# A change to a kernel

A Trainium2 kernel in raw Bass. Each change is traced through the code before it is run; then its result is given, and at the end why.

## The inputs

From the reference program:

~~~python
D_MODEL = 1024
BATCH = 1
SEQ = 512
DEPTH = 2
DEC_BATCH = 8
DEC_SEQ = 16
PAST_LEN = 256
CHUNK = 64
EPS = 1e-6
N_EVEN = (DEPTH + 1) // 2
N_ODD = DEPTH // 2
A_HEADS = 4
A_DK = 128
A_DV = 128
A_KW = A_HEADS * A_DK
A_VW = A_HEADS * A_DV
B_HEADS = 4
B_DK = 128
B_DV = 128
B_KW = B_HEADS * B_DK
B_VW = B_HEADS * B_DV
ROPE_BASE = 10000.0
IN0_WIDTH = 2 * A_KW + 2 * A_VW + 2 * B_KW + 2 * B_VW
MIX_WIDTH = A_VW + B_VW
C_HEADS = 4
C_INNER = 2 * D_MODEL
C_DH = C_INNER // C_HEADS
C_CONV = 4
C_BLOCK = 4
C_NBLK = C_INNER // C_BLOCK
D_FF = -(-8 * D_MODEL // (3 * 256)) * 256
kernel_name = 'hybrid_hgrn2_retnet_mlstm_stream_step'
_drawn_inputs = setup_inputs
def setup_inputs(seed: int = 0) -> dict:
    key = jax.random.key(seed)
    ks = iter(jax.random.split(key, 48))
    f32 = jnp.float32
    nrm = lambda shape, scale: scale * jax.random.normal(next(ks), shape, f32)
    gain = lambda shape: 1.0 + 0.05 * jax.random.normal(next(ks), shape, f32)
    return {
        'x_prompt': nrm((BATCH, SEQ, D_MODEL), 1.0),
        'x_sample': nrm((DEC_BATCH, DEC_SEQ, D_MODEL), 1.0),
        'state_hgrn': nrm((N_EVEN, DEC_BATCH, A_HEADS, A_DK, A_DV), 0.5),
        'state_ret': nrm((N_EVEN, DEC_BATCH, B_HEADS, B_DK, B_DV), 0.5),
        'state_mlstm_c': nrm((N_ODD, DEC_BATCH, C_HEADS, C_DH, C_DH), 0.1),
        'state_mlstm_n': nrm((N_ODD, DEC_BATCH, C_HEADS, C_DH), 0.1),
        'state_mlstm_m': nrm((N_ODD, DEC_BATCH, C_HEADS), 1.0),
        'state_conv': nrm((N_ODD, DEC_BATCH, C_CONV - 1, C_INNER), 1.0),
        'norm_mix': gain((DEPTH, D_MODEL)),
        'norm_ffn': gain((DEPTH, D_MODEL)),
        'norm_final': gain((D_MODEL,)),
        'w_in0': nrm((N_EVEN, D_MODEL, IN0_WIDTH), D_MODEL ** -0.5),
        'lb_logits': nrm((N_EVEN + 1, A_KW), 0.5),
        'hgrn_norm': gain((N_EVEN, A_DV)),
        'ret_norm': gain((N_EVEN, B_DV)),
        'w_out0': nrm((N_EVEN, MIX_WIDTH, D_MODEL), MIX_WIDTH ** -0.5),
        'w_up1': nrm((N_ODD, D_MODEL, 2 * C_INNER), D_MODEL ** -0.5),
        'conv_w': nrm((N_ODD, C_CONV, C_INNER), C_CONV ** -0.5),
        'conv_b': nrm((N_ODD, C_INNER), 0.02),
        'w_q1': nrm((N_ODD, C_NBLK, C_BLOCK, C_BLOCK), C_BLOCK ** -0.5),
        'w_k1': nrm((N_ODD, C_NBLK, C_BLOCK, C_BLOCK), C_BLOCK ** -0.5),
        'w_v1': nrm((N_ODD, C_NBLK, C_BLOCK, C_BLOCK), C_BLOCK ** -0.5),
        'w_ig': nrm((N_ODD, 3 * C_INNER, C_HEADS), (3 * C_INNER) ** -0.5),
        'b_ig': nrm((N_ODD, C_HEADS), 0.1),
        'w_fg': nrm((N_ODD, 3 * C_INNER, C_HEADS), (3 * C_INNER) ** -0.5),
        'b_fg': jnp.linspace(3.0, 6.0, C_HEADS, dtype=f32)[None, :] + nrm((N_ODD, C_HEADS), 0.1),
        'mlstm_norm': gain((N_ODD, C_DH)),
        'mlstm_skip': gain((N_ODD, C_INNER)),
        'w_down1': nrm((N_ODD, C_INNER, D_MODEL), C_INNER ** -0.5),
        'w_ffn_gate': nrm((DEPTH, D_MODEL, D_FF), D_MODEL ** -0.5),
        'w_ffn_up': nrm((DEPTH, D_MODEL, D_FF), D_MODEL ** -0.5),
        'w_ffn_down': nrm((DEPTH, D_FF, D_MODEL), D_FF ** -0.5),
    }
def setup_inputs(seed=0):
    import zlib
    import numpy as np
    out = dict(_drawn_inputs(seed))
    spreads = {}
    factors = {'mlstm_norm': 2.968, 'mlstm_skip': 4.634}
    for name, (base, spread) in spreads.items():
        noise = np.random.default_rng([zlib.crc32(name.encode()), seed]).standard_normal(out[name].shape)
        drawn = base * np.exp(spread * noise) if base else spread * noise
        out[name] = __import__('jax').numpy.asarray(drawn.astype(out[name].dtype))
    for name, factor in factors.items():
        out[name] = (out[name] * factor).astype(out[name].dtype)
    return out
~~~

## The kernel

This version passes the check below. Parts that the changes do not touch are left out, as marked.

~~~python
from contextlib import ExitStack
import concourse.bass as bass
from concourse import mybir
F32 = mybir.dt.float32
F32R = mybir.dt.float32r
U8 = mybir.dt.uint8
ACT = mybir.ActivationFunctionType
ALU = mybir.AluOpType
P = 128
D = 1024
SEQ, NB, TS = 512, 8, 16
NP = SEQ // P
# ... lines 13 to 28 left out
LEVELS = (1, 2, 4, 8, 16, 32, 64)
# ... lines 30 to 44 left out
CON = {}
_at = 0
for _name, _n in (("ones", 128), ("eps", 1), ("ident", 128), ("perm", 128), ("reset", T), ("ind", 8), ("tail", 8),
                  ("glast", 8), ("bd", 128), ("caus", 256), ("sel", 512)):
    CON[_name] = _at
    _at += _n
N_CON = _at
class Steps:
    def __init__(self, sem, names, base=0):
        self.sem, self.names, self.n, self.base = sem, {x: i + 1 for i, x in enumerate(names)}, len(names), base
    def at(self, name, r=0):
        return r * self.n + self.base + self.names[name]
    def rounds(self, r):
        return r * self.n + self.base
def trunk(nc, io):
    ctx = ExitStack()
    with ctx:
        sem = lambda name: ctx.enter_context(nc.semaphore(name))
        top = [16512]
        def sb(name, shape, dt=F32, at=None):
            n = mybir.dt.size(dt)
            for x in shape[1:]:
                n *= x
            n = (n + 31) // 32 * 32
            if at is None:
                off = top[0]
                top[0] += n
            else:
                off = at[0]
                at[0] += n
            assert top[0] <= 229312, (name, top[0])
            return nc.alloc_sbuf_tensor_at(name, shape, dt, offset=off)
# ... lines 77 to 88 left out
        con = sb("con", [P, N_CON])
        at_m = top[0]
        masks = sb("masks", [P, len(LEVELS), P], U8)
        eps = con[:, CON["eps"]:CON["eps"] + 1]
        ident = con[:, CON["ident"]:CON["ident"] + P]
        ones = con[:, CON["ones"]:CON["ones"] + P]
        perm = con[:, CON["perm"]:CON["perm"] + P]
        reset = con[:, CON["reset"]:CON["reset"] + T]
        at_r = top[0]
        a0, r0 = [at_a], [at_r]
# ... lines 99 to 101 left out
        ga = {x: sb(f"a_{x}", [P, T], at=a0) for x in ("f", "k", "b", "eb", "q", "kh", "att")}
# ... lines 103 to 108 left out
        bst = sb("bst", [P, P], at=a0)
        ast = sb("ast", [P, P], at=a0)
        mid = [sb(f"mid{t}", [P, P], at=a0) for t in range(NP - 1)]
        lbt = sb("lbt", [P, 5, H], at=a0)
        assert a0[0] <= at_a + 2 * 16 * T * 4, a0[0] - at_a
        gb = {x: sb(f"b_{x}", [P, T], at=r0) for x in ("q", "k", "t", "kt", "vt")}
        ga["kt"] = sb("a_kt", [P, T], at=r0)
        ga["vt"] = sb("a_vt", [P, T], at=r0)
# ... lines 117 to 122 stand in the diff
        nacc = sb("nacc", [P, T], at=n0)
        rstd = sb("rstd", [P, T], at=n0)
        ntmp = [sb(f"ntmp{s}", [P, T], at=n0) for s in range(4)]
        ffg = ntmp[0:2]
        ffs = [sb(f"ffs{s}", [P, T], at=n0) for s in range(2)]
        fft = [sb(f"fft{s}", [P, T], at=n0) for s in range(2)]
        yt = ntmp + ffs + fft
        psd = [ctx.enter_context(nc.psum_tensor(f"psd{s}", [P, 2, 512], F32)) for s in range(2)]
        psm = ctx.enter_context(nc.psum_tensor("psm", [P, 4, 512], F32))
# ... lines 132 to 147 left out
        def pe_dense(pe, n, g, hi, lo, k0=0, nk=8, first=True, last=True, ready=None, between=None,
# ... lines 149 to 155 left out
            for k in ks:
# ... lines 157 to 164 left out
                st, en = first and k == ks[0], last and not more and k == ks[-1]
                pe.matmul(o0, wh, x0, start=st, stop=False)
                pe.matmul(o1, wh, x1, start=st, stop=False)
# ... lines 168 to 177 left out
        class Norm:
# ... lines 179 to 217 left out
            def low_raw(self, v, k):
# ... lines 219 to 221 left out
                one = lambda x: x[:, bass.ds(k, 1), :].rearrange("p a c -> p (a c)")
                v.scalar_tensor_tensor(one(self.raw[1]), one(xT), par[:, bass.ds(self.gain + k, 1)],
# ... lines 224 to 227 left out
            def add(self, v, k, s):
# ... lines 229 to 232 left out
                v.tensor_tensor(nacc[:], nacc[:], sq[s][:], ALU.add).then_inc(self.acc_done, 1)
            def vec(self, v):
                if self.own_sum:
                    self.begin(v)
                    for k in range(KD):
                        self.add(v, k, k % 2)
# ... lines 239 to 302 left out
        raw3 = xh, xl
        norm3 = Norm("n3", PAR["ffn"] + 8, G_N3, U_FF1, lambda k: left(G_DN1 + k), raw=raw3)
        normf = Norm("nf", PAR["final"], G_NF, None, lambda k: left(G_NF - 8 + k), final=True)
        NL = len(LEVELS)
        z_done = Steps(sem("z_done"), ["aq", "af", "ai", "ag", "bq", "bk", "bv", "bg"])
        lv = [("p", l) for l in range(NL + 1)]
        aV = Steps(sem("aV"), ["f", "k", "b", "q", "dk0", "dk1", "kh"]
                   + [x for l in range(NL) for x in ((("d1", l), ("d0", l)))][:2] + [("cp", 0)]
                   + [x for l in range(NL) for x in (
                       [("qk1", l), ("qk0", l)] + ([("d1", l + 1), ("d0", l + 1)] if l + 1 < NL else []) + [("cp", l + 1)])]
                   + ["S0", "S1", "S2", "S3", "vm", "Sd", "Sa0", "Sa1", "u0", "u1", "mixg", "mixn"])
        aS = Steps(sem("aS"), ["ln", "eb", "ek"] + [("g", l) for l in range(NL)] + ["vt", "kt", "sq", "lnr", "r"])
        aP = Steps(sem("aP"), [("p", l) for l in range(NL + 1)] + ["vt", "kt", "st", "o", "s0", "s1", "oS", "n"])
        bV = Steps(sem("bV"), ["tq", "sq", "q", "tk", "sk", "k", "d0", "d1", "qh0", "qh1",
                   "S0", "S1", "S2", "S3", "vm", "Sa0", "Sa1", "u0", "u1", "mixn", "mixg"])
        bS = Steps(sem("bS"), ["vt", "kt0", "kt1", "sq", "lnr", "r"])
        bP = Steps(sem("bP"), ["pq", "pk", "vt", "kt", "att", "st", "o", "s0", "s1", "oS", "n"])
        a_in = sem("a_in")
        b_in = sem("b_in")
        a_out = sem("a_out")
        b_out = sem("b_out")
        lb_done = sem("lb_done")
        lb_act = sem("lb_act")
        cp_turn = sem("cp_turn")
        bank = [psm[:, i, :] for i in range(4)]
        def tt(i):
            return slice(i * P, (i + 1) * P)
        def a_pe_level(pe, h, l):
            if l == 0:
# ... lines 332 to 340 left out
            for t in range(tiles):
                lhs = ga["k"][:, tt(t)] if l == 0 else qk[(l - 1) % 2][:, tt(t)]
                rhs = zq[:, tt(t)] if l == 0 else lhs
                o = b0[:, tt(t)] if t < NP else b1[:, 0:P]
                mm = pe.matmul(o, lhs, rhs, start=True, stop=True)
            mm.then_inc(aP.sem, 1)
        def pe_turn(pe, src, b0, b1, done):
            for t in range(NP + 1):
                o = b0[:, tt(t)] if t < NP else b1[:, 0:P]
                mm = pe.transpose(o, src[:, tt(t)], ident)
            mm.then_inc(done, 1)
        def pe_states(pe, h, g, PS, VS, kt_at, SS, att, q):
            pe.wait_ge(SS.sem, SS.at(kt_at, h))
            for t in range(NP):
                mm = pe.matmul(bank[2 + t % 2][:, tt(t // 2)], g["kt"][:, tt(t)], g["vt"][:, tt(t)], start=True,
                               stop=True)
            mm.then_inc(PS.sem, 1)
            for t in range(NP):
                pe.matmul(bank[0][:, tt(t)], g["vt"][:, tt(t)], att[:, tt(t)], start=(t == 0), stop=False,
                          skip_group_check=True)
            for t in range(1, NP):
                pe.wait_ge(VS.sem, VS.at(f"S{t - 1}", h))
                mm = pe.matmul(bank[0][:, tt(t)], mid[t - 1][:], q[:, tt(t)], start=False, stop=(t == NP - 1),
                               skip_group_check=True)
            mm.then_inc(PS.sem, 1)
        def pe_sample(pe, h, g, PS, VS, smp, s_in, att, q):
# ... lines 367 to 374 stand in the diff
                          skip_group_check=True)
            mm = pe.matmul(bank[1][:, 0:P], g["vt"][:, tt(NP)], att[:, tt(NP)], start=False, stop=True,
                           skip_group_check=True)
            mm.then_inc(PS.sem, 1)
        def pe_headnorm(pe, h, PS, SS, src):
            pe.wait_ge(SS.sem, SS.at("sq", h))
            pe.matmul(bank[2][:, 0:HT], ones, src[:, 0:HT], start=True, stop=True)
            pe.matmul(bank[3][:, 0:HT], ones, src[:, HT:T], start=True, stop=True).then_inc(PS.sem, 1)
        def a_pe_turns(pe, h):
            pe.wait_ge(aV.sem, aV.at(("cp", NL - 1), h))
            pe_turn(pe, zi, bank[0], bank[1], aP.sem)
            pe.wait_ge(aV.sem, aV.at(("cp", NL), h))
            pe_turn(pe, ga["kh"], bank[2], bank[3], aP.sem)
        def a_pe_head(pe, h):
            pe_states(pe, h, ga, aP, aV, "kt", aS, ga["att"], ga["q"])
        def a_pe_tail(pe, h):
            pe.wait_ge(aV.sem, aV.at("S3", h))
            pe_sample(pe, h, ga, aP, aV, asmp, a_in, ga["att"], ga["q"])
        def a_pe_norm(pe, h):
            pe_headnorm(pe, h, aP, aS, ga["kh"])
        def b_pe_rot(pe, h):
            pe.wait_ge(z_done.sem, z_done.at("bk", h))
            pe.matmul(bank[0][:, 0:HT], perm, zbq[:, 0:HT], start=True, stop=True)
            pe.matmul(bank[1][:, 0:HT], perm, zbq[:, HT:T], start=True, stop=True).then_inc(bP.sem, 1)
            pe.wait_ge(aS.sem, aS.at("lnr", h))
            pe.matmul(bank[2][:, 0:HT], perm, zbk[:, 0:HT], start=True, stop=True)
            pe.matmul(bank[3][:, 0:HT], perm, zbk[:, HT:T], start=True, stop=True).then_inc(bP.sem, 1)
        def b_pe_turns(pe, h):
            pe.wait_ge(z_done.sem, z_done.at("bv", h))
            pe.wait_ge(bV.sem, bV.at("sq", h))
            pe_turn(pe, zbv, bank[0], bank[1], bP.sem)
        def b_pe_turn_k(pe, h):
            pe.wait_ge(bV.sem, bV.at("k", h))
            pe_turn(pe, gb["k"], bank[2], bank[3], bP.sem)
        def b_pe_scores(pe, h):
            pe.wait_ge(bS.sem, bS.at("vt", h))
            for t in range(NP + 1):
                o = bank[0][:, tt(t)] if t < NP else bank[1][:, 0:P]
                mm = pe.matmul(o, gb["k"][:, tt(t)], gb["q"][:, tt(t)], start=True, stop=True)
            mm.then_inc(bP.sem, 1)
        def b_pe_states(pe, h):
            pe.wait_ge(bV.sem, bV.at("qh1", h))
            pe_states(pe, h, gb, bP, bV, "kt1", bS, gb["t"], gb["q"])
        def b_pe_tail(pe, h):
            pe.wait_ge(bV.sem, bV.at("S3", h))
            pe_sample(pe, h, gb, bP, bV, bsmp, b_in, gb["t"], gb["q"])
        def b_pe_norm(pe, h):
            pe_headnorm(pe, h, bP, bS, gb["k"])
# ... lines 423 to 426 left out
        def a_vec_gates(v, h):
            lbh, omh = lbt[:, 3, bass.ds(h, 1)], lbt[:, 4, bass.ds(h, 1)]
            v.wait_ge(z_done.sem, z_done.at("af", h))
            v.tensor_scalar(ga["f"][:], zf[:], omh, lbh, ALU.mult, ALU.add).then_inc(aV.sem, 1)
            v.wait_ge(aV.sem, aV.at("f", h))
            v.tensor_scalar(ga["k"][:], ga["f"][:], -1.0, 1.0, ALU.mult, ALU.add).then_inc(aV.sem, 1)
            v.wait_ge(aS.sem, aS.at("ln", h))
            v.tensor_tensor_scan(ga["b"][:], reset, ga["f"][:], 0.0, ALU.mult, ALU.add).then_inc(aV.sem, 1)
            v.wait_ge(aS.sem, aS.at("eb", h))
            v.tensor_tensor(ga["q"][:], zq[:], ga["eb"][:], ALU.mult).then_inc(aV.sem, 1)
            for lo, n, w in ((0, NP, P), (SEQ, NB, TS)):
                b = seqs(ga["b"], lo, n, w)
                v.tensor_tensor(seqs(ga["kh"], lo, n, w), b[:, :, w - 1:w].broadcast_to([P, n, w]), b,
# ... lines 440 to 444 left out
        def a_vec_diff(v, h, l):
# ... lines 446 to 449 left out
            mid = b[:, :, 0, m - 1:m].broadcast_to([P, n, m])
# ... lines 451 to 454 left out
        def a_vec_qk(v, h, l):
# ... lines 456 to 459 left out
            if l >= 2:
                v.wait_ge(aP.sem, aP.at(("p", l - 1), h))
            v.tensor_tensor(o[:, :, 1, :], four(zq)[:, :, 1, :], g[:, :, 1, :], ALU.mult).then_inc(aV.sem, 1)
            v.tensor_tensor(o[:, :, 0, :], four(ga["k"])[:, :, 0, :], g[:, :, 0, :], ALU.mult).then_inc(aV.sem, 1)
        def a_vec_take(v, h, l):
            b0, b1 = 2 * (l % 2), 2 * (l % 2) + 1
            att = ga["att"]
            v.wait_ge(aP.sem, aP.at(("p", l), h))
            if l == 0:
                v.tensor_tensor(seqs(att, 0, NP, P), bank[b0].rearrange("p (n w) -> p n w", w=P),
                                ident.unsqueeze(1).broadcast_to([P, NP, P]), ALU.mult)
                v.tensor_tensor(att[:, SEQ:T], bank[b1][:, 0:P], ident, ALU.mult).then_inc(aV.sem, 1)
# ... lines 472 to 475 left out
            if LEVELS[l - 1] < TS:
                v.copy_predicated(att[:, SEQ:T], mk, bank[b1][:, 0:P])
            v.copy_predicated(seqs(att, 0, NP, P), mk.unsqueeze(1).broadcast_to([P, NP, P]),
# ... lines 479 to 483 left out
        def a_vec_levels(v, h):
            a_vec_take(v, h, 1)
            for l in range(1, NL):
                a_vec_qk(v, h, l)
                if l + 1 < NL:
                    a_vec_diff(v, h, l + 1)
                a_vec_take(v, h, l + 1)
        def vec_prompt_states(v, h, PS, VS, S, out, decay):
            v.wait_ge(PS.sem, PS.at("st", h))
            for t in range(NP):
                src = bank[2 + t % 2][:, tt(t // 2)]
                if t == 0:
                    v.tensor_copy(mid[0][:], src).then_inc(VS.sem, 1)
                    continue
                v.wait_ge(VS.sem, VS.at(f"S{t - 1}", h))
                if t == NP - 1 and (not isinstance(h, int) or h):
                    v.wait_ge(out, 16 * (2 * h))
# ... lines 501 to 510 stand in the diff
            vec_mask_v(v, h, ga, aV, aS)
            if beside is not None:
                beside()
            v.wait_ge(aP.sem, aP.at("oS", h))
            dec = seqs(ga["eb"], SEQ, NB, TS)[:, :, TS - 1:TS].broadcast_to([P, NB, P])
# ... lines 516 to 523 stand in the diff
            v.wait_ge(aV.sem, aV.at("u1", h))
            v.tensor_scalar(mix[:, bass.ds(h, 1), :].rearrange("p a c -> p (a c)"), ga["att"][:],
                            par[:, PAR["hgrn"]:PAR["hgrn"] + 1], None, ALU.mult).then_inc(aV.sem, 1)
            v.wait_ge(aS.sem, aS.at("r", h))
            v.wait_ge(aV.sem, aV.at("mixg", h))
            m = mix[:, bass.ds(h, 1), :].rearrange("p a c -> p (a c)")
            v.tensor_tensor(m, m, ga["kh"][:], ALU.mult).then_inc(aV.sem, 1)
        def b_vec_rot(v, h):
            for z, o, b0, st in ((zbq, gb["q"], 0, ("tq", "sq", "pq")), (zbk, gb["k"], 2, ("tk", "sk", "pk"))):
# ... lines 533 to 535 left out
                v.wait_ge(bP.sem, bP.at(st[2], h))
                v.tensor_tensor(two(gb["t"][:]), psm[:, b0:b0 + 2, 0:HT], two(sin[:]), ALU.mult).then_inc(bV.sem, 1)
                v.wait_ge(bV.sem, bV.at(st[1], h))
                v.tensor_tensor(o[:], o[:], gb["t"][:], ALU.add).then_inc(bV.sem, 1)
                v.wait_ge(bV.sem, bV.at("q" if b0 == 0 else "k", h))
        def b_vec_scores(v, h):
            v.wait_ge(bP.sem, bP.at("att", h))
            v.wait_ge(b_in, 16 * 3 * (h + 1))
            v.tensor_tensor(seqs(gb["t"], 0, NP, P), bank[0].rearrange("p (n w) -> p n w", w=P),
                            dret[:, 0:1, :].broadcast_to([P, NP, P]), ALU.mult).then_inc(bV.sem, 1)
            v.tensor_tensor(gb["t"][:, SEQ:T], bank[1][:, 0:P], dret[:, 1, :], ALU.mult).then_inc(bV.sem, 1)
            v.tensor_tensor(seqs(gb["q"], 0, NP, P), seqs(gb["q"], 0, NP, P),
                            win[:, 0:1, :].broadcast_to([P, NP, P]), ALU.mult).then_inc(bV.sem, 1)
            v.tensor_tensor(gb["q"][:, SEQ:T], gb["q"][:, SEQ:T], win[:, 1, :], ALU.mult).then_inc(bV.sem, 1)
        def b_vec_states(v, h):
            vec_prompt_states(v, h, bP, bV, bst, b_out,
                              lambda t: con[:, bass.ds(CON["glast"] + 2 * h, 1)])
# ... lines 553 to 560 stand in the diff
        def b_vec_mix(v, h):
            v.wait_ge(bS.sem, bS.at("sq", h))
            v.wait_ge(z_done.sem, z_done.at("bg", h))
            v.scalar_tensor_tensor(gb["t"][:], gb["t"][:], par[:, PAR["ret"]:PAR["ret"] + 1], zbg[:], ALU.mult,
                                   ALU.mult).then_inc(bV.sem, 1)
            v.wait_ge(bV.sem, bV.at("mixn", h))
            v.wait_ge(bS.sem, bS.at("r", h))
            v.tensor_tensor(mix[:, bass.ds(h + 4, 1), :].rearrange("p a c -> p (a c)"), gb["t"][:], gb["k"][:],
                            ALU.mult).then_inc(bV.sem, 1)
        def in0_evac(a, h, j):
# ... lines 571 to 574 left out
            if again:
                user = {"aq": (aV, ("qk1", NL - 1)), "af": (aV, "f"), "ai": (aP, "vt"), "ag": (aV, "u1"),
                        "bq": (bV, "k"), "bk": (bV, "k"), "bv": (bP, "vt"), "bg": (bV, "mixg")}[name]
                a.wait_ge(user[0].sem, user[0].at(user[1], h - 1))
                if name == "bk":
                    a.wait_ge(bP.sem, bP.at("pk", h - 1))
                if name == "bq":
                    a.wait_ge(bP.sem, bP.at("pq", h - 1))
                if name == "aq":
                    a.wait_ge(aP.sem, aP.at(("p", 0), h - 1))
# ... lines 585 to 603 left out
        def act_turned(a, h, dst, b0, PS, SS, name, scales=(1.0, 1.0), steps=1):
            a.wait_ge(PS.sem, PS.at(name, h))
# ... lines 606 to 609 left out
        def a_act_turns(a, h):
            act_turned(a, h, ga["vt"], 0, aP, aS, "vt")
            act_turned(a, h, ga["kt"], 2, aP, aS, "kt")
        def act_headnorm(a, h, PS, VS, SS, src, buf):
            a.wait_ge(VS.sem, VS.at("u1", h))
            a.activation(buf[:], src[:], ACT.Square).then_inc(SS.sem, 1)
            ln_exp_set(a)
            a.wait_ge(PS.sem, PS.at("n", h))
# ... lines 618 to 620 left out
        def a_act_norm(a, h):
            act_headnorm(a, h, aP, aV, aS, ga["att"], ga["kh"])
        def b_act_turns(a, h):
            act_turned(a, h, gb["vt"], 0, bP, bS, "vt")
            tail = lambda i: con[:, bass.ds(CON["tail"] + 2 * h + i, 1)]
            act_turned(a, h, gb["kt"], 2, bP, bS, "kt", (tail(0), tail(1)), 2)
        def b_act_norm(a, h):
            act_headnorm(a, h, bP, bV, bS, gb["t"], gb["k"])
# ... lines 629 to 689 left out
        NOFF = NP * (NP - 1) // 2
        att = sb("att", [P, T + NOFF * P], at=r3)
# ... lines 692 to 709 left out
        class MLstm:
            def __init__(self):
# ... lines 712 to 721 left out
                self.gP = Steps(sem("m_gP"), ["gate", "sel", "a"])
                self.gS = Steps(sem("m_gS"), ["pre", "abs", "exp", "ln", "E", "W", "a"])
                self.gV = Steps(sem("m_gV"), ["f", "i", "lf", "b", "i2", "l2", "lm", "ix", "lx", "m", "M", "a",
                                              "w0", "w1", "w2", "mo0", "mo1", "cpo", "cso"])
                kts, units = range(KH), range(NB)
                self.P = Steps(sem("m_P"), [(x, k) for k in kts for x in ("qk", "v", "tk")]
# ... lines 728 to 732 left out
                self.V = Steps(sem("m_V"), [(x, k) for k in kts for x in ("v", "x")]
                               + [("qh", 0), ("qh", 1)] + [("ex", t) for t in tiles5]
                               + [("qh", 2), "wl0", "wl1", "att", ("qh", 3), "dec0", "dec1", "w2", "w3", "w4"]
# ... lines 736 to 739 left out
                self.S = Steps(sem("m_S"), [(x, k) for k in kts for x in ("k", "x", "q", "tk")]
# ... lines 741 to 743 left out
                self.G = Steps(sem("m_G"), [("h", k) for k in range(1, KH)] + [("s", k) for k in range(1, KH)] + ["sD"])
                self.PT = Steps(sem("m_PT"), ["tok", "sumS", "varS"])
                self.VT = Steps(sem("m_VT"), [("ln", k) for k in kts] + [("sk", 0), ("sk", 1), "xcS", ("sk", 2), ("sk", 3)]
                                + [("lnS", k) for k in kts] + [("skS", k) for k in kts])
                self.ST = Steps(sem("m_ST"), ["numS", "sqS", "lnvS", "rsS"] + [("hi", k) for k in kts] + ["hiS"])
                self.GT = Steps(sem("m_GT"), [("z", k) for k in kts] + [("lo", k) for k in kts] + ["zS", "loS"])
                self.B = sem("m_B")
                self.X = sem("m_X")
# ... lines 752 to 762 left out
            def evac_x(self, a, i, s):
                g = G_UP1 + Z_RAW + s
                a.wait_ge(pe_unit, U_UP1 + Z_RAW + 2 * i + s + 1)
                dst = xp[:, bass.ds(2 * i + s, 1), :].rearrange("p a c -> p (a c)")
# ... lines 767 to 808 left out
            def act(self, a):
# ... lines 810 to 862 left out
                a.activation(t1[:], t1[:], ACT.Ln, bias=con[0:H, CON["ones"]:CON["ones"] + 1]).then_inc(S_.sem, 1)
# ... lines 864 to 902 left out
                link(v.tensor_reduce(odd[:], con[:, CON["ind"]:CON["ind"] + NB].rearrange("p (j o) -> p o j", o=2),
                                     mybir.AxisListType.X, ALU.add))
# ... lines 905 to 907 left out
                link(v.tensor_copy(n_smp[:, 1:1 + NB], con[:, CON["ind"]:CON["ind"] + NB]))
# ... lines 909 to 918 left out
            def vec(self, v):
# ... lines 920 to 944 left out
                st = lambda r: r[:, SEQ:T].rearrange("p (b c) -> p b c", c=TS)
# ... lines 946 to 949 left out
                v.tensor_scalar(fgr[:], pM[0][0:H, 0:T], gsm[:, 1:2], None, ALU.add).then_inc(V_.sem, 1)
                v.tensor_scalar(igr[:], pM[1][0:H, 0:T], gsm[:, 0:1], None, ALU.add).then_inc(V_.sem, 1)
# ... lines 952 to 954 left out
                v.tensor_tensor_scan(bro[:], reset[0:H, :], fgr[:], 0.0, ALU.mult, ALU.add).then_inc(V_.sem, 1)
                v.tensor_copy(i2[:], igr[:]).then_inc(V_.sem, 1)
                v.tensor_copy(l2[:], fgr[:]).then_inc(V_.sem, 1)
                v.tensor_tensor(mo[:, 0:NB].unsqueeze(2), first(fgr), m0, ALU.add).then_inc(V_.sem, 1)
                v.wait_ge(V_.sem, V_.at("lm"))
                v.tensor_tensor(first(i2), first(i2), mo[:, 0:NB].unsqueeze(2), ALU.max).then_inc(V_.sem, 1)
                v.memset(first(l2), NEVER).then_inc(V_.sem, 1)
                v.wait_ge(V_.sem, V_.at("lx"))
                v.tensor_tensor_scan(mro[:], l2[:], i2[:], 0.0, ALU.add, ALU.max).then_inc(V_.sem, 1)
# ... lines 964 to 972 left out
                v.tensor_tensor(st(rowW), st(rowM), m0.broadcast_to([H, NB, TS]), ALU.add).then_inc(V_.sem, 1)
                v.tensor_copy(mo[:, 0:1], mro[:, SEQ - 1:SEQ]).then_inc(V_.sem, 1)
                v.tensor_copy(mo[:, 1:1 + NB].unsqueeze(2), st(mro)[:, :, TS - 1:TS]).then_inc(V_.sem, 1)
# ... lines 976 to 1051 left out
            def pe_tokens(self, pe, h, k, between=None):
# ... lines 1053 to 1059 left out
                if k == 0:
                    pe.wait_ge(self.X, h + 1)
# ... lines 1062 to 1070 left out
                pe.transpose(bank[3][:, tt(0)], kT[:, k, tt(NP)], ident).then_inc(P_.sem, 1)
# ... lines 1072 to 1082 left out
            def pe_tail_var(self, pe, h):
# ... lines 1084 to 1086 left out
                pe.matmul(bank[2][:, P:2 * P], ones, att[:, SEQ:T], start=False, stop=True).then_inc(self.PT.sem, 1)
# ... lines 1088 to 1109 left out
            def pe_head(self, pe, h):
# ... lines 1111 to 1144 left out
                for f in range(KH):
                    for c in range(NP):
                        pe.matmul(U[f][:, tt(c)], vtok[:, c, tt(f)], att[:, tt(c)], start=(c == 0), stop=(c == 0),
                                  skip_group_check=True)
# ... lines 1149 to 1157 left out
                for c in range(NP - 1):
                    mm = pe.matmul(B[0][:, P * (c + 1):SEQ], ones, part[c], start=False, stop=(c == NP - 2),
                                   skip_group_check=True)
# ... lines 1161 to 1179 left out
            def pe_normalisers(self, pe, h):
                P_, V_, S_ = self.P, self.V, self.S
                for c in range(NP):
                    mm = pe.matmul(bank[1][GW * c:GW * (c + 1), :], n_one, ktok[:, c, :], start=True, stop=c > 0,
                                   skip_group_check=True)
# ... lines 1185 to 1206 left out
            def blocks(self, pool, h, k):
# ... lines 1208 to 1210 left out
                for j in range(3):
                    w = wqkv[:, j, KH * h + k:KH * h + k + 1, :]
                    pool.tensor_tensor(blk[k % 2][:, j, :].rearrange("p (b o) -> p b o", o=4),
                                       con[:, CON["bd"]:CON["bd"] + P].rearrange("p (b o) -> p b o", o=4),
                                       w.broadcast_to([P, P // 4, 4]), ALU.mult).then_inc(self.B, 1)
            def vec_head(self, v, h):
                P_, V_, S_, T_ = self.P, self.V, self.S, self.VT
                for k in range(KH):
                    v.wait_ge(P_.sem, P_.at(("v", k), h))
                    v.tensor_copy(vtok[:, 0:NP, tt(k)], B[2].rearrange("p (t c) -> p t c", c=P)).then_inc(V_.sem, 1)
# ... lines 1221 to 1241 left out
                v.tensor_copy(wl[:, 0:NP].unsqueeze(2), seqs(att, 0, NP, P)[:, :, P - 1:P]).then_inc(V_.sem, 1)
# ... lines 1243 to 1246 left out
                v.tensor_tensor(att[:, 0:T], att[:, 0:T], pD[0][:, 0:T], ALU.mult).then_inc(V_.sem, 1)
# ... lines 1248 to 1265 left out
                for u in range(NB):
                    self.vec_beside(v, h, u)
                    o, k = self.unit(u)
                    for j in range(KH):
                        v.wait_ge(P_.sem, P_.at(("su", u, j), h))
                        C, b = Cs[HOME[h][u]][:, j, :], NP + 2 * j + o
                        v.scalar_tensor_tensor(C, C, dec[:, b:b + 1], U[j], ALU.mult, ALU.add).then_inc(V_.sem, 1)
            def vec_beside(self, v, h, u):
                P_, V_, S_ = self.P, self.V, self.S
                ns = nS[:, h, :, :]
                if u == 0:
                    v.tensor_tensor(rt[:].rearrange("p k (b c) -> p k b c", c=TS),
                                    qT[:, :, SEQ:T].rearrange("p k (b c) -> p k b c", c=TS),
                                    ns.unsqueeze(3).broadcast_to([P, KH, NB, TS]), ALU.mult).then_inc(V_.sem, 1)
# ... lines 1280 to 1282 left out
                elif u == 1:
                    v.wait_ge(S_.sem, S_.at("dnS", h))
                    both = bank[0][:, P:P + NW * KH].rearrange("p (k b) -> p k b", b=NW)
                    v.tensor_copy(nP[:, h, :].unsqueeze(2), both[:, :, 0:1]).then_inc(V_.sem, 1)
# ... lines 1287 to 1292 left out
                elif u == 3:
                    v.wait_ge(P_.sem, P_.at("sum", h))
                    for k in range(KH):
                        hk = hb[:, KH * h + k, 0:SEQ]
                        v.scalar_tensor_tensor(hk, B[0], -1.0 / DH, hk, ALU.mult, ALU.add).then_inc(V_.sem, 1)
# ... lines 1298 to 1303 left out
            def vec_skip(self, v, h, ks):
                for k in ks:
                    ft = KH * h + k
                    v.wait_ge(self.VT.sem, self.VT.at(("ln", k), h))
                    v.scalar_tensor_tensor(xc[:, ft, 0:SEQ], xc[:, ft, 0:SEQ], par[:, PAR["skip"] + ft:PAR["skip"] + ft + 1],
                                           hb[:, ft, 0:SEQ], ALU.mult, ALU.add).then_inc(self.VT.sem, 1)
            def vec_center_s(self, v, h):
                hs = hb[:, KH * h:KH * (h + 1), SEQ:T]
                v.wait_ge(self.PT.sem, self.PT.at("sumS", h))
                v.scalar_tensor_tensor(hs, bank[2][:, 0:P].unsqueeze(1).broadcast_to([P, KH, P]), -1.0 / DH, hs, ALU.mult,
                                       ALU.add).then_inc(self.VT.sem, 1)
            def vec_skip_s(self, v, h):
# ... lines 1316 to 1320 left out
                for k in range(KH):
                    ft = KH * h + k
                    v.wait_ge(self.VT.sem, self.VT.at(("lnS", k), h))
                    v.scalar_tensor_tensor(xc[:, ft, SEQ:T], xc[:, ft, SEQ:T], par[:, PAR["skip"] + ft:PAR["skip"] + ft + 1],
                                           hb[:, ft, SEQ:T], ALU.mult, ALU.add).then_inc(self.VT.sem, 1)
# ... lines 1326 to 1340 left out
            def act_streams(self, a, h):
                x = xp[:, KH * h:KH * (h + 1), NCONV - 1 + SEQ:XW].rearrange("p k (b c) -> p k b c", c=XS)
                a.activation(xs[:].rearrange("p k (b c) -> p k b c", c=TS), x[:, :, :, NCONV - 1:XS], ACT.Copy)\
                    .then_inc(self.X, 1)
            def act_head(self, a, h):
# ... lines 1346 to 1366 left out
                a.activation(att[:, 0:T], att[:, 0:T], ACT.Exp).then_inc(S_.sem, 1)
# ... lines 1368 to 1387 left out
                a.activation(att[:, 0:SEQ], B[0], ACT.Abs).then_inc(S_.sem, 1)
# ... lines 1389 to 1395 left out
                a.activation(att[:, SEQ:T], bank[0][:, 0:P], ACT.Abs).then_inc(S_.sem, 1)
# ... lines 1397 to 1402 left out
                for c0, c1 in ((0, SEQ), (SEQ, T)):
                    a.activation(att[:, c0:c1], att[:, c0:c1], ACT.Square, scale=DSCALE).then_inc(S_.sem, 1)
# ... lines 1405 to 1416 left out
                a.wait_ge(P_.sem, P_.at("R", h))
# ... lines 1418 to 1452 left out
            def pool_head(self, pool, h):
# ... lines 1454 to 1477 left out
                for k in range(1, KH):
# ... lines 1479 to 1481 left out
                    pool.tensor_tensor(one, one, kT[:, k, 0:SEQ], ALU.add).then_inc(G_.sem, 1)
                pool.wait_ge(G_.sem, G_.at(("s", KH - 1), h))
                pool.wait_ge(S_.sem, S_.at("D", h))
                pool.tensor_tensor(one, one, att[:, 0:SEQ], ALU.add).then_inc(G_.sem, 1)
# ... lines 1486 to 1605 left out
        def vec_residual(v, units, g0, norm=None):
            if norm is not None:
                norm.begin(v)
            def tile(i, s):
                v.wait_ge(pe_unit, units[0] + units[1] * (2 * i + s + 1))
                x = xT[:, bass.ds(2 * i + s, 1), :].rearrange("p a (c d) -> p (a c) d", c=2)
                v.tensor_tensor(x, x, psd[(g0 + s) % 2][:, :, 0:HT], ALU.add).then_inc(evac[(g0 + s) % 2], 1)
# ... lines 1613 to 1627 left out
        class FeedForward:
# ... lines 1629 to 1638 left out
            def act(self, a):
                for f, before, u, g in self.parts():
                    with a.Fori(0, f // 2) as i:
                        for s in range(2):
# ... lines 1643 to 1648 left out
                            a.activation(self.h[0][:, bass.ds(2 * i + s, 1), :].rearrange("p a c -> p (a c)"), fft[s][:],
                                         ACT.Copy).then_inc(self.hi, 1)
            def vec(self, v):
                v.wait_ge(self.norm.std_done, 2)
                for f, before, u, g in self.parts():
                    with v.Fori(0, f // 2) as i:
                        for s in range(2):
# ... lines 1656 to 1666 left out
                            one = lambda x: x[:, bass.ds(2 * i + s, 1), :].rearrange("p a c -> p (a c)")
# ... lines 1668 to 1686 left out
        def _(sp):
# ... lines 1688 to 1690 left out
            first = CON["ident"]
            sp.dma_start(con[:, 0:first], io["con"][:, 0:first]).then_inc(con_in, 16)
# ... lines 1693 to 1697 left out
            sp.dma_start(con[:, first:], io["con"][:, first:]).then_inc(con_all, 16)
            def stream(u0, u1, shift=0):
                with sp.Fori(u0 // 2, u1 // 2) as i:
                    for s in range(2):
                        sp.wait_ge(w_split, 2 * i + s - 1)
                        sp.dma_start(wraw[s][:], io["w"][bass.ds(2 * i + s + shift, 1)].rearrange("a p k c -> p (a k) c"))\
# ... lines 1704 to 1741 left out
        def _(a):
            def load_head(h):
# ... lines 1744 to 1746 left out
                a.dma_start(asmp[:], io["st_hgrn"][bass.ds(h, 1)].rearrange("a p b v -> p (a b) v")).then_inc(a_in, 16)
                a.dma_start(bsmp[:], io["st_ret"][bass.ds(h, 1)].rearrange("a p b v -> p (a b) v")).then_inc(b_in, 16)
                a.dma_start(dret[:], io["dret"][bass.ds(h, 1)].rearrange("a p b v -> p (a b) v")).then_inc(b_in, 16)
                a.dma_start(win[:], io["win"][bass.ds(h, 1)].rearrange("a p b v -> p (a b) v")).then_inc(b_in, 16)
            def store_a(h):
                a.wait_ge(aV.sem, aV.at("Sa1", h))
                a.dma_start(io["hgrn_p"][bass.ds(h, 1)].rearrange("a p v -> p (a v)"), ast[:]).then_inc(a_out, 16)
                a.dma_start(io["hgrn_s"][bass.ds(h, 1)].rearrange("a p b v -> p (a b) v"), asmp[:]).then_inc(a_out, 16)
            def store_b(h):
                a.wait_ge(bV.sem, bV.at("Sa1", h))
                a.dma_start(io["ret_p"][bass.ds(h, 1)].rearrange("a p v -> p (a v)"), bst[:]).then_inc(b_out, 16)
                a.dma_start(io["ret_s"][bass.ds(h, 1)].rearrange("a p b v -> p (a b) v"), bsmp[:]).then_inc(b_out, 16)
            a.wait_ge(con_in, 16 * 2)
            norm0.act(a)
            for r in range(2):
                a.wait_ge(lb_done, 2)
# ... lines 1763 to 1765 left out
            a.dma_start(vmask[:, 0:NL, :], io["masks"]).then_inc(tab_in, 16)
# ... lines 1767 to 1826 left out
        def _(v):
# ... lines 1828 to 1830 left out
            v.tensor_tensor(lbt[:, 0, :], lg[:, 0, :], lg[:, 1, :], ALU.max).then_inc(lb_done, 1)
            v.wait_ge(lb_done, 1)
            v.tensor_tensor(lbt[:, 1:3, :], lg, lbt[:, 0:1, :].broadcast_to([P, 2, H]), ALU.subtract)\
                .then_inc(lb_done, 1)
            v.wait_ge(lb_act, 2)
            v.tensor_tensor(lbt[:, 0, :], lbt[:, 1, :], lbt[:, 2, :], ALU.add).then_inc(lb_done, 1)
            v.wait_ge(lb_done, 3)
            v.reciprocal(lbt[:, 0, :], lbt[:, 0, :]).then_inc(lb_done, 1)
            v.wait_ge(lb_done, 4)
            v.tensor_tensor(lbt[:, 3, :], lbt[:, 1, :], lbt[:, 0, :], ALU.mult).then_inc(lb_done, 1)
            v.wait_ge(lb_done, 5)
            v.tensor_scalar(lbt[:, 4, :], lbt[:, 3, :], -1.0, 1.0, ALU.mult, ALU.add).then_inc(lb_done, 1)
            v.wait_ge(lb_done, 6)
# ... lines 1844 to 1850 stand in the diff
                    b_vec_rot(v, h - 1)
                    b_vec_scores(v, h - 1)
                    b_vec_states(v, h - 1)
                    vec_mask_v(v, h - 1, gb, bV, bS)
                a_vec_gates(v, h)
                a_vec_diff(v, h, 0)
                if prev:
                    b_vec_tail(v, h - 1)
                a_vec_first_level(v, h)
# ... lines 1860 to 1887 left out
            for k in range(KD):
# ... lines 1889 to 1891 left out
                v.tensor_tensor(x, x, psd[(G_DN1 + k) % 2][:, :, 0:HT], ALU.add).then_inc(evac[(G_DN1 + k) % 2], 1)
                norm3.low_raw(v, k)
                norm3.add(v, k, k % 2)
# ... lines 1895 to 1984 left out
def _constants():
    import numpy as np
    f = np.float32
    con = np.zeros((P, N_CON), f)
    con[:, CON["ident"]:CON["ident"] + P] = np.eye(P)
    con[:, CON["ones"]:CON["ones"] + P] = 1
# ... lines 1991 to 1995 left out
    con[:, CON["perm"]:CON["perm"] + P] = perm
# ... lines 1997 to 1999 left out
    con[:, CON["reset"]:CON["reset"] + T] = ~start
    con[:, CON["ind"]:CON["ind"] + NB] = np.arange(P)[:, None] // TS == np.arange(NB)
    lg = np.log1p(-np.exp2(-5.0 - np.arange(H)))
    i = np.arange(P)
    for h in range(H):
        con[:, CON["tail"] + 2 * h] = np.exp(lg[h] * (P - 1 - i))
        con[:, CON["tail"] + 2 * h + 1] = np.exp(lg[h] * (TS - 1 - i % TS))
        con[:, CON["glast"] + 2 * h] = np.exp(lg[h] * P)
        con[:, CON["glast"] + 2 * h + 1] = np.exp(lg[h] * TS)
    con[:, CON["eps"]] = EPS
    con[:, CON["bd"]:CON["bd"] + P] = i[:, None] // 4 == i // 4
    s, j = i[:, None], i[None, :]
    same = s // TS == j // TS
    con[:, CON["caus"]:CON["caus"] + P] = np.where(s <= j, 0, NEVER)
    con[:, CON["caus"] + P:CON["caus"] + 2 * P] = np.where((s <= j) & same, 0, NEVER)
    for h in range(H):
        con[h, CON["sel"] + h * P:CON["sel"] + (h + 1) * P] = 1
# ... lines 2017 to 2030 left out
    return {"con": con, "masks": masks, "dret": dret, "win": win, "cos": np.cos(ang).astype(f),
# ... lines 2032 to 2034 left out
    def tiles(w, order=None):
# ... lines 2036 to 2048 left out
        out, at = [], 0
# ... lines 2050 to 2073 left out
    more = {"wgx": wgx, "wqkv": wqkv, "gsm": gsm, "st_n": st_n, "st_c": st_c, "conv": conv}
# ... lines 2075 to 2103 left out
~~~

## The check

Each version is built for the chip and then run in the instruction-level simulator with its race detector on. The run must end, and the outputs must be finite and agree with the reference within bounds. A version can fail by a data race, a semaphore race, a deadlock, NaN or inf, wrong values, a read of memory that it has not written, or a refusal by the build. The simulator fills memory that was never written with NaN and refuses most reads of bytes that still belong to an earlier tile.

## Change 1, to the kernel above

~~~diff
--- before.py
+++ after.py
@@ -117,6 +117,8 @@
         asmp = sb("asmp", [P, NB, P], at=r0)
         bsmp = sb("bsmp", [P, NB, P], at=r0)
         vmask = sb("vmask", [P, NB, P], at=r0)
+        vpar = vmask[:, 0:2, :]
+        even = sb("even", [P, 2], at=r0)
         assert r0[0] <= 229312, r0[0]
         n0 = [at_r]
         sq = [sb(f"sq{s}", [P, T], at=n0) for s in range(2)]
@@ -367,8 +369,12 @@
             pe.wait_ge(s_in, 16 * (h + 1))
             pe.wait_ge(VS.sem, VS.at("vm", h))
             for r in range(2):
-                pe.matmul(bank[2 + r], g["kt"][:, tt(NP)], vmask[:, 4 * r:4 * r + 4, :].rearrange("p b v -> p (b v)"),
-                          start=True, stop=True).then_inc(PS.sem, 1)
+                for j in (2 * r, 2 * r + 1):
+                    rows_ = slice(32 * j, 32 * (j + 1))
+                    mm = pe.matmul(bank[2 + j % 2][:, 2 * P * (j // 2):2 * P * (j // 2 + 1)], g["kt"][rows_, tt(NP)],
+                                   vpar[rows_].rearrange("p o v -> p (o v)"), start=True, stop=True,
+                                   skip_group_check=True)
+                mm.then_inc(PS.sem, 1)
             for b in range(NB):
                 c = b * TS
                 pe.matmul(bank[1][:, c:c + TS], smp[:, b, :], q[:, SEQ + c:SEQ + c + TS], start=(b == 0), stop=False,
@@ -501,10 +507,11 @@
                 dst = mid[t] if t < NP - 1 else S
                 v.scalar_tensor_tensor(dst[:], mid[t - 1][:], decay(t), src, ALU.mult, ALU.add).then_inc(VS.sem, 1)
         def vec_mask_v(v, h, g, VS, SS):
-            ind = con[:, CON["ind"]:CON["ind"] + NB]
             v.wait_ge(SS.sem, SS.at("vt", h))
-            v.tensor_tensor(vmask[:], g["vt"][:, tt(NP)].unsqueeze(1).broadcast_to([P, NB, P]),
-                            ind.unsqueeze(2).broadcast_to([P, NB, P]), ALU.mult).then_inc(VS.sem, 1)
+            v.tensor_tensor(vpar, g["vt"][:, tt(NP)].unsqueeze(1).broadcast_to([P, 2, P]),
+                            even[:].unsqueeze(2).broadcast_to([P, 2, P]), ALU.mult).then_inc(VS.sem, 1)
+        def of_bank(smp, r):
+            return smp[:].rearrange("p (g r o) v -> p r g (o v)", g=2, r=2)[:, r]
         def a_vec_states(v, h):
             vec_prompt_states(v, h, aP, aV, ast, a_out, lambda t: ga["eb"][:, t * P + P - 1:t * P + P])
         def a_vec_tail(v, h, beside=None):
@@ -516,8 +523,8 @@
             v.tensor_tensor(asmp[:], asmp[:], dec, ALU.mult).then_inc(aV.sem, 1)
             v.wait_ge(aV.sem, aV.at("Sd", h))
             for r in range(2):
-                s = asmp[:, 4 * r:4 * r + 4, :].rearrange("p b v -> p (b v)")
-                v.tensor_tensor(s, s, bank[2 + r], ALU.add).then_inc(aV.sem, 1)
+                s = of_bank(asmp, r)
+                v.tensor_tensor(s, s, bank[2 + r].rearrange("p (g c) -> p g c", g=2), ALU.add).then_inc(aV.sem, 1)
             v.wait_ge(z_done.sem, z_done.at("ag", h))
             v.tensor_tensor(ga["att"][:, 0:SEQ], bank[0], zg[:, 0:SEQ], ALU.mult).then_inc(aV.sem, 1)
             v.tensor_tensor(ga["att"][:, SEQ:T], bank[1][:, 0:P], zg[:, SEQ:T], ALU.mult).then_inc(aV.sem, 1)
@@ -553,8 +560,9 @@
         def b_vec_tail(v, h):
             v.wait_ge(bP.sem, bP.at("oS", h))
             for r in range(2):
-                s = bsmp[:, 4 * r:4 * r + 4, :].rearrange("p b v -> p (b v)")
-                v.scalar_tensor_tensor(s, s, con[:, bass.ds(CON["glast"] + 2 * h + 1, 1)], bank[2 + r], ALU.mult,
+                s = of_bank(bsmp, r)
+                v.scalar_tensor_tensor(s, s, con[:, bass.ds(CON["glast"] + 2 * h + 1, 1)],
+                                       bank[2 + r].rearrange("p (g c) -> p g c", g=2), ALU.mult,
                                        ALU.add).then_inc(bV.sem, 1)
             v.tensor_copy(gb["t"][:, 0:SEQ], bank[0]).then_inc(bV.sem, 1)
             v.tensor_copy(gb["t"][:, SEQ:T], bank[1][:, 0:P]).then_inc(bV.sem, 1)
@@ -1844,7 +1852,9 @@
             v.wait_ge(con_all, 16)
             v.wait_ge(tab_in, 16 * 3)
             v.tensor_copy(masks[:], vmask[:, 0:NL, :]).then_inc(lb_done, 1)
-            v.wait_ge(lb_done, 7)
+            v.tensor_reduce(even[:], con[:, CON["ind"]:CON["ind"] + NB].rearrange("p (j o) -> p o j", o=2),
+                            mybir.AxisListType.X, ALU.add).then_inc(lb_done, 1)
+            v.wait_ge(lb_done, 8)
             def head(h, prev):
                 if prev:
                     a_vec_tail(v, h - 1)
~~~

### Trace

1. The hunks, in order.
 - Allocation: `vpar = vmask[:, 0:2, :]` is a view of [128, 2, 128]; `even`, [128, 2] F32, takes one 32-byte slot at `r0` after `vmask`.
 - `pe_sample`: two full-array matmuls become four 32-row matmuls over banks 2 and 3, with one `PS` increment after each pair.
 - `vec_mask_v` writes `vpar` from `vt` and `even`, with one `VS` increment; `of_bank` is a new 3-D view of the sample state.
 - `a_vec_tail` and `b_vec_tail` add banks 2 and 3 through that view.
 - Setup: a `tensor_reduce` writes `even`, and the final wait on `lb_done` goes from 7 to 8.

2. Space. The printed `r0` tensors are five `gb` and two `ga` of 2560 bytes (17920) and three [128, 8, 128] of 4096 bytes (12288), in total 30208; `even` makes 30240. The overlay at the same `at_r` through `n0` has `sq` 2, `nacc`, `rstd`, `ntmp` 4, `ffs` 2 and `fft` 2, which is 12 × 2560 = 30720 bytes. On the printed lines `r0` therefore stays below the end of the other overlay. Lines 77 to 88, which allocate ahead of `at_r`, are left out, so the absolute total cannot be formed; growth is 32 bytes.

3. Who else owns those bytes? On the printed offsets `even` starts at 30208, inside `fft1` (28160 to 30720). The neighbouring `vmask` (26112 to 30208) lies under `fft` as well, so `even` has the same lifetime class as `vmask`: written at setup, used in the heads, and clobbered only when the feed-forward starts. The printed uses of `fft` are in `FeedForward`, after the heads. The first norm's `sq`, `nacc`, `rstd` and `ntmp` end at 20480. No printed writer falls between the setup and the last head.

4. The value of `even`. `ind[p, b]` is 1 where `p // 16 == b`. The view `"p (j o) -> p o j"` with o=2 gives [128, 2, 4], and reducing X sums over j. For p=0 stream 0 gives (1, 0); for p=20 stream 1 gives (0, 1); for p=127 stream 7 gives (0, 1). Output [128, 2] matches. `ind` lies after `ident` in `con`, so it comes with the second DMA, and `v.wait_ge(con_all, 16)` stands before the reduce.

5. The count of `lb_done`. Increments on the Vector queue are max 1, subtract 2, add 3, reciprocal 4, mult 5, tensor_scalar 6, `masks` copy 7, reduce 8. `wait_ge(lb_done, 8)` needs all eight. Could another waiter be misled? The printed one on ScalarE is `a.wait_ge(lb_done, 2)`, whose meaning is unchanged. The copy and the reduce are neighbours without a wait, but they share no bytes: one reads `vmask` and writes `masks`, the other reads `con` and writes `even`. The wait at 8 also covers the copy's read of `vmask` before `vpar` overwrites it.

6. `vec_mask_v`. `vpar[p, o, v] = vt[p, v] * even[p, o]`. Both broadcasts are [128, 2, 128], all in SBUF from partition 0. Reads of `vt` stay behind `SS.at("vt")`. Overwriting `vpar` for b while the PE still reads it for a: `a_vec_tail` waits for `oS`, the last of a's sample matmuls, before the later b mask is issued; the next a mask follows `b_vec_tail`, which waits for b's `oS`. Closed in both directions.

7. The four matmuls by hand.
 - r=0, j=0: rows 0:32, bank 2, columns 0:256. j=1: rows 32:64, bank 3, columns 0:256; increment `s0`.
 - r=1, j=2: rows 64:96, bank 2, columns 256:512. j=3: rows 96:128, bank 3, columns 256:512; increment `s1`.
 - `kt[rows_, 512:640]` is [32, 128] and `vpar[rows_]` is [32, 256]; K=32, M=128, N=256, 1 KiB inside one bank. Starts 0/32/64/96 agree between both operands, and the Trainium skill's TensorE page gives those as row tile positions.
 - Columns hold (o, v) for stream 2j + o; the parity mask removes the other stream of the 32 rows. All four row blocks are written, so both banks are filled.

8. Accumulate bits. j=2 has `start=True` in bank 2 after j=0 filled its left half. The PSUM page states that only the bits are cleared, not data, and nothing accumulates later onto j=0's columns. The left half survives. Increments per head stay two, so `aP` and `bP` need no renumbering.

9. Can the PE collide with itself? j=0 and j=2 write bank 2 from different row tiles, with no wait between; j=1 and j=3 do the same in bank 3. The same page says that different row tiles may not access one bank at the same time and that software must keep them apart. Alternating banks separates neighbours only. On the chip this is an open hazard. For the check, both instructions are on one in-order queue and write disjoint columns, so no two bytes are touched twice. Whether the race detector treats row tiles as concurrent is not shown; this stays a possible B.

10. Readers of the half-filled banks. Before, `s0` meant that bank 2 was complete; now it means only the left halves. Does a printed wait use `s0`? The tails wait on `oS`, which follows both pairs. Writers into banks 2 and 3 stay behind `VS.at("S3")`, the last read of the prompt states. Closed.

11. The addition. `"p (g r o) v -> p r g (o v)"` with g=r=2 leaves o=2: b = 4g + 2r + o. Bank r, columns 256g + 128o + v, holds j = 2g + r, stream 4g + 2r + o. They agree; for example stream 5 is g=1, r=0, o=1, bank 2 columns 384:512. The view [128, 2, 256] has strides 512 and 1, and `bank[2 + r].rearrange` is the same shape. Each VectorE instruction has one PSUM input. r=0 and r=1 cover streams 0, 1, 4, 5 and 2, 3, 6, 7, all eight, in place and disjoint; `Sd` is awaited before them in a.

12. Weighing. Indices, counts, lifetimes and operand shapes agree. The riskiest new access is bank 2 written by row tiles 0 and 64 without a wait; on the simulated queue the instruction order and disjoint columns close it, while a bank-conflict model across row tiles would open it. A smaller risk is the unseen space total. The forecast is a pass.

Verdict before the run: it passes the check (chance of passing: 73 in 100).

### Result

The version failed with a data race.

~~~text
PsumBankConflict: PSUM bank conflict (core 0): PE WRITE(psm) and the earlier PE WRITE(psm) both use PSUM bank 6, partitions 0-31, and nothing orders them: the earlier instruction is PE instruction #471 and engine PE is only synchronized with PE instructions through #439. PSUM collision: two Tensor Engine matmuls from different row tiles (stationary operands at SBUF partitions 0 and 64, tiling mode 32x128) write the same PSUM bank quadrant (partitions 0-127 and 0-127) without ordering. The PE array runs different row tiles of one tiling mode concurrently; on trn2 this is NRT error 1004 (PSUM_COLLISION) at 4 or more fp32 columns per matmul and silently wrong sums at 1-2 columns.
Prior Instruction I-5196 :  PE Matmult wait:S[aV]>=R[PE_tmp_5193] out=[dt.float32@psm_set+1024:[[2048, 128], [1, 256]]] in=[dt.float32@vmask_102_set:[[1024, 32], [1, 256]], dt.float32@a_kt_98_set+512:[[640, 32], [1, 128]]] start_tensor_calc=True stop_tensor_calc=True tile_size=(32, 128) tile_position=(0, 0) 
Current Instruction I-5198 :  PE Matmult out=[dt.float32@psm_set+1280:[[2048, 128], [1, 256]]] in=[dt.float32@vmask_102_set+65536:[[1024, 32], [1, 256]], dt.float32@a_kt_98_set+41472:[[640, 32], [1, 128]]] start_tensor_calc=True stop_tensor_calc=True tile_size=(32, 128) tile_position=(64, 0) 
~~~

## Trying a fix

Step 9 names this pair. The current write I-5198 is j=2 (row 64, psm+1280); the prior I-5196 is j=0 (row 0, psm+1024), both bank 6. A repair must order r=1 after r=0; waiting for `s0` does so, also for j=1 and j=3.

~~~diff
--- before.py
+++ after.py
@@ -370,4 +370,6 @@
             pe.wait_ge(VS.sem, VS.at("vm", h))
             for r in range(2):
+                if r == 1:
+                    pe.wait_ge(PS.sem, PS.at("s0", h))
                 for j in (2 * r, 2 * r + 1):
                     rows_ = slice(32 * j, 32 * (j + 1))
~~~

The increment `s0` sits on j=1, and matmuls finish in program order, so the wait puts j=0 and j=1 before j=2 and j=3 in both banks, for `aP` and `bP` alike. No increment is added, and `s0` needs nothing issued after the wait, so counts hold and no deadlock arises. What remains is a later fault that the first stop hid, such as `even` or the reordered addition; steps 3 and 11 make both unlikely. Chance of passing: 88 in 100.

The patched version passed the check.

The pass confirms that ordering the second pair behind `s0` removes the conflict, without renumbering; the patched version was not run on a chip. The wait cures the fault in both banks and for both `aP` and `bP`. "A repair must order r=1 after r=0" asks for more than the rule, which needs only j=2 after j=0 and j=3 after j=1. The wait gives up the overlap between the two pairs, also that of j=2 with j=1, which write different banks; j=0 and j=1 may still overlap, as may j=2 and j=3. The printed code shows no other place to mend.

## Why change 1 failed

The deciding rule, in the message and on the Trainium skill's PSUM page, is that different row tiles of one tiling mode run concurrently and must not write the same 32-partition quadrant of one bank at the same time; disjoint columns do not help. Each of the four outputs covers all 128 partitions, so tiles that share a bank share all its quadrants. Before the change each of the two state matmuls in `pe_sample` took all 128 rows of `g["kt"]` and had a bank to itself. The hazard is real on the chip too: error 1004 comes at four or more fp32 columns per matmul, and each matmul here writes 256.

The trace in hindsight. Step 9 found the exact pair, cited the rule and called the hazard open on the chip, then set it aside for the check: "For the check, both instructions are on one in-order queue and write disjoint columns, so no two bytes are touched twice." Queue order was taken as enough, although the rule is about a bank and not about bytes, and the check lists a data race among the ways to fail. Step 12 repeated this as "the instruction order and disjoint columns close it". The printed slices, the bank formula and the absence of a wait between j=1 and j=2 already showed the collision, in every head.

Step 8 is right about the accumulate bits, and step 10 that no printed wait used `s0`; neither point orders the row tiles.

To carry over. When a full-row matmul is split into row tiles, list each tile's start partition beside its output bank and output partitions. Where two different row tiles of one tiling mode write the same 32-partition quadrant of one bank, the second must be made to wait, directly or through another engine, until the first has completed, whatever columns they write and although both are on TensorE.
